# A change to a kernel

A Trainium2 kernel in raw Bass. Each change is traced through the code before it is run; then its result is given, and at the end why.

## The inputs

From the reference program:

~~~python
D_MODEL = 2048
BATCH = 1
SEQ = 256
DEPTH = 1
ATT_HEADS = 16
ATT_KV_HEADS = 2
HEAD_DIM = 64
ATT_WIDTH = ATT_HEADS * HEAD_DIM
KV_WIDTH = ATT_KV_HEADS * HEAD_DIM
GROUP = ATT_HEADS // ATT_KV_HEADS
WINDOW = 128
BLOCK = 128
ROT_DIM = HEAD_DIM // 4
ROPE_THETA = 500000.0
HG_HEADS = 8
HG_EXPAND = 128
HG_HEAD_V = 128
HG_F_WIDTH = HG_HEADS * HG_EXPAND
HG_V_WIDTH = HG_HEADS * HG_HEAD_V
CHUNK = 64
N_LB = DEPTH + 1
FFN_HIDDEN = ((8 * D_MODEL // 3 + 255) // 256) * 256
N_MOD = 6
IN_COLS = ATT_WIDTH + 2 * KV_WIDTH + 2 * HG_F_WIDTH + 2 * HG_V_WIDTH + 2 * D_MODEL
EPS = 1e-6
MIX_WIDTH = D_MODEL
HEAD_DIM_2 = 128
ATTN_WIDTH = MIX_WIDTH // 2
ATTN_HEADS = ATTN_WIDTH // HEAD_DIM_2
POOL_WIDTH = MIX_WIDTH - ATTN_WIDTH
POOL_WINDOWS = (2, 4, 8, 16)
POOL_GROUPS = len(POOL_WINDOWS)
POOL_GROUP_WIDTH = POOL_WIDTH // POOL_GROUPS
IN_WIDTH = 3 * ATTN_WIDTH + POOL_WIDTH
MOBA_BLOCK = 256
MOBA_TOPK = 3
Q_CHUNK = 64
REL_BUCKETS = 32
REL_MAX_DIST = 1024
NEG = -1e30
def setup_inputs(seed=0):
    out = dict(first_inputs(seed))
    for name, value in second_inputs(seed + 1).items():
        if name != "x":
            out[name + "_2"] = value
    return out
def setup_inputs(seed=0):
    import zlib
    import numpy as np
    out = dict(_drawn_inputs(seed))
    spreads = {}
    factors = {'attn_sinks': 2.972,
     'hg_lower_bounds': 3.87,
     'hg_norm': 3.149,
     'attn_norm_g_2': 5.415,
     'q_norm_g_2': 8.0,
     'k_norm_g_2': 8.0,
     'ffn_norm_g_2': 4.986,
     'conv_b_2': 8.0}
    for name, (base, spread) in spreads.items():
        noise = np.random.default_rng([zlib.crc32(name.encode()), seed]).standard_normal(out[name].shape)
        drawn = base * np.exp(spread * noise) if base else spread * noise
        out[name] = __import__('jax').numpy.asarray(drawn.astype(out[name].dtype))
    for name, factor in factors.items():
        out[name] = (out[name] * factor).astype(out[name].dtype)
    return out
~~~

## The kernel

This version passes the check below. Parts that the changes do not touch are left out, as marked.

~~~python
import math
import numpy as np
import concourse.bass as bass
from concourse import mybir
from contextlib import ExitStack
F32 = mybir.dt.float32
R32 = mybir.dt.float32r
BF16 = mybir.dt.bfloat16
I32 = mybir.dt.int32
ALU = mybir.AluOpType
ACT = mybir.ActivationFunctionType
AX = mybir.AxisListType
ds = bass.ds
P = 128
S = 256
D = 2048
DT = D // P
HEADS1, KV1, HD1 = 16, 2, 64
ROT = HD1 // 4
THETA = 500000.0
HGH = 8
CH = 64
LEVELS = (32, 16, 8, 4, 2, 1)
HID = 5632
HIDT = HID // P
HEADS2 = 8
BUCKETS, MAX_DIST = 32, 1024
WINDOWS = (2, 4, 8, 16)
EPS = 1e-6
NEG = -1e30
TINY = 1e-19
KC = 4
CW = 256
RING = 4
# ... lines 35 to 40 stand in the diff
                  ("g_post_ffn", DT), ("sinks", HEADS1), ("lb0", HGH), ("lb1", HGH), ("hg_norm", 1),
                  ("attn_norm_g_2", DT), ("q_norm_g_2", 1), ("k_norm_g_2", 1), ("pool_scale_2", 8),
                  ("ffn_norm_g_2", DT), ("conv_w_2", 3 * 2 * HIDT), ("conv_b_2", 2 * HIDT)):
    PAR[_name] = (_n, _n + _w)
    _n += _w
NPAR = _n
CON = {}
_n = 0
for _name, _w in (("ident", P), ("flip", P), ("rope_swap", P), ("kv_pick", 2 * P),
                  ("inv_freq", 1), ("band_mask", 3 * P), ("chunk_scan", S)):
    CON[_name] = (_n, _n + _w)
    _n += _w
NCON = _n
HANKEL_W = 3 * P
def constants():
    con = np.zeros((P, NCON), np.float32)
    p = np.arange(P)
    def put(name, a):
        con[:, CON[name][0]:CON[name][1]] = a.reshape(P, -1)
    put("ident", np.eye(P))
    put("flip", np.eye(P)[::-1])
# ... lines 62 to 91 left out
    scan = np.ones((P, S))
# ... lines 93 to 103 left out
class Job:
    def __init__(self, name, iters, groups, ada=()):
        self.name, self.iters, self.groups, self.ada = name, iters, groups, list(ada)
        self.chunks = [g[2] // KC for g in groups]
        self.offs = [sum(self.chunks[:n]) for n in range(len(groups))]
        self.n = sum(self.chunks)
# ... lines 110 to 112 left out
        self.at = [p + sum(a < p for a in self.ada) for p in range(self.n)]
        assert iters == 1 or (self.per % RING == 0 and self.n % RING == 0 and len(groups) % 2 == 0)
    def ada_at(self, k):
        p = self.ada[k]
        return self.at[p] + 1 + (k - self.ada.index(p))
def two_block_kernel(nc, xT, params, cons, level_in, count_in, hot_in, rel_bias, pos, w_ada, w_in, w_attn, w_hgrn, w_out,
                     w_ffn_in, w_ffn_out, w_in2, pool_w, w_out2, w_up, w_down, out, stop_after=None):
    ctx = ExitStack()
    with ctx:
# ... lines 122 to 132 left out
        par = place("par", [P, NPAR])
        con = place("con", [P, NCON])
        ones = place("ones", [P, P])
# ... lines 136 to 140 left out
        mod = place("mod", [P, 6 * DT])
        coef = place("coef", [P, 4, DT])
# ... lines 143 to 149 left out
        X = place("X", [P, DT, 2 * S], R32)
        mx, mx1, negm, den, es = [place(n, [P, 2, 4]) for n in ("mx", "mx1", "negm", "den", "es")]
        lbc = place("lbc", [P, 6, HGH])
        REG = cursor[0]
        KB = 1024
        first_acc = place("first_acc", [P, 2, ADA_CB], at=REG)
        stage = [place(f"stage{n}", [P, ADA_CB], at=REG + ((8 + 4 * n) if n < 8 else (56 + 4 * n)) * KB)
                 for n in range(STAGES)]
# ... lines 158 to 215 left out
                                              ("negm2", [P, 2, 4], F32), ("den2", [P, 2, 4], F32))
        PW = S + 16
        dve_pads = seq(REG + 80 * KB, *[(n, [P, 2, PW], F32) for n in ("pa", "pb_", "pc")])
        pool_pads = seq(REG + 68 * KB, *[(n, [P, 2, PW], F32) for n in ("ga", "gb", "gc")])
        pwt = place("pwt", [P, 4, 2, S], at=REG + 60 * KB)
        pful = place("pful", [P, 8, S], at=REG + 68 * KB)
        hank_dram = nc.dram_tensor("hank_dram", (HEADS2, HANKEL_W), F32, kind="Internal")
        psg = ctx.enter_context(nc.psum_tensor("psg", [P, 4, 512], F32))
        pss = ctx.enter_context(nc.psum_tensor("pss", [P, 4, 512], F32))
        def sem(name):
            return ctx.enter_context(nc.semaphore(name))
        landed = [sem(f"landed{n}") for n in range(RING)]
        raw_used = sem("raw_used")
        hi_ready = sem("hi_ready")
        pe_chunk = sem("pe_chunk")
        half_ready = sem("half_ready")
        ps_free = sem("ps_free")
        par_in, con_in, x_in, misc_in = sem("par_in"), sem("con_in"), sem("x_in"), sem("misc_in")
        ones_set = sem("ones_set")
        x_back = sem("x_back")
# ... lines 236 to 242 stand in the diff
        gate_ready, full_ready, fhi_ready, opnd_ready = sem("gate_ready"), sem("full_ready"), sem("fhi_ready"), sem("opnd_ready")
        sq_ready, ss_ready, rs_ready, nrm_full, nrm_hi, nrm_out = [sem(n) for n in
            ("sq_ready", "ss_ready", "rs_ready", "nrm_full", "nrm_hi", "nrm_out")]
        y_ready = sem("y_ready")
        out_done = sem("out_done")
        S1 = {n: sem("a1_" + n) for n in ("trig", "tab", "swap", "kr", "dup", "dupo", "vt", "vo", "qswap", "qr",
                                          "s", "mx", "e", "es", "pn", "pt", "pto", "pv", "hi", "lo", "kv_now", "step")}
        SH = {n: sem("hg_" + n) for n in ("act", "prep", "ln", "cp", "d", "exp", "pr", "vt", "vo", "sa", "sb", "ma", "mb",
                                          "sc", "sco", "o", "oo", "sq", "ss", "rs", "full", "hi", "lo", "lbm", "lbe")}
        S2 = {n: sem("a2_" + n) for n in ("sq", "ss", "rs", "qk", "vt", "vo", "row", "rowo", "dr", "hk", "s", "mx", "e",
                                          "pn", "pt", "pto", "pv", "ao", "hi", "lo", "mix", "mixp", "step", "pw", "pwm", "pfu", "phi", "plo")}
        gate_half, level_ld = sem("gate_half"), sem("level_ld")
        local, hl, mul_done, add_done, cmid = [sem(n) for n in ("dve_local", "hg_local", "mul_done", "add_done", "cmid")]
        SC = {n: sem("cv_" + n) for n in ("zero", "aff", "acc")}
        def col(i, c0, step):
            return c0 + i * step
        def wide(W, k0, kt, c0, step=0):
            return (W.rearrange("(k p) n -> p k n", p=P), k0, kt, c0, step)
        GATE_A, GATE_H = NP1 * P, NP1 * P + D
        def spread(n):
# ... lines 263 to 285 left out
        ADA_FIRST = 4
        r, h, G, m = RING, 0, 0, ADA_FIRST
        for n, j in enumerate(jobs):
            j.r0, j.h0, j.G0, j.m0 = r, h, G, m
            j.next = jobs[n + 1] if n + 1 < len(jobs) else None
            j.prev = jobs[n - 1] if n else None
            r += j.iters * j.per
            h += j.iters * j.n
            G += j.iters * len(j.groups)
            m += j.iters if j.ada else 0
        J = {j.name: j for j in jobs}
        def landing(j, i, k):
            return j.r0 + i * j.per + k
        def slot_of(j, k):
            return (j.r0 + k) % RING
        def landed_at(j, i, k):
            return 16 * ((j.r0 + k) // RING + 1) + i * (16 * j.per // RING)
        def ahead(j, i, p, final):
            q = p + RING
            if q < j.n:
                return j, i, q
# ... lines 307 to 312 stand in the diff
            if q >= RING:
                return landing(j, i, j.at[q - RING])
            if not is_first(i):
                return landing(j, i - 1, j.at[j.n - RING + q])
            if j.prev is None:
                return q
            return landing(j.prev, j.prev.iters - 1, j.prev.at[j.prev.n - RING + q])
        def group_no(j, i, g):
            return j.G0 + i * len(j.groups) + g
        def bank_of(j, g):
            return 2 * ((j.G0 + g) % 2)
        def chunks_done(j, i, g):
            return j.h0 + i * j.n + j.offs[g] + j.chunks[g]
        def sums_done(j, i, g):
            return group_no(j, i, g) + 2
        def all_sums(j):
            return sums_done(j, j.iters - 1, len(j.groups) - 1)
        def w_src(j, i, q):
            g, c = j.where[q]
            W, k0, kt, c0, step = j.groups[g]
            return W[:, k0 + c * KC:k0 + (c + 1) * KC, ds(c0 + i * step, CW)]
# ... lines 334 to 356 left out
        if stop_after is not None:
            RUN = RUN[:RUN.index(stop_after) + 1] if stop_after in RUN else []
# ... lines 359 to 368 left out
        def pooled(eng, step, g, pads):
# ... lines 370 to 374 left out
            src, dst, width = a, b, 1
            for _ in range(g + 1):
                step(eng.tensor_tensor(dst[:, :, 2 * width - 1:], src[:, :, 2 * width - 1:],
                                       src[:, :, width - 1:PW - width], ALU.add))
                src, dst, width = dst, (c if dst is b else b), 2 * width
            cnt = inv_count[:, g * S:(g + 1) * S][:, None, :].broadcast_to((P, 2, S))
            step(eng.tensor_tensor(a[:, :, 16:], src[:, :, 16:], cnt, ALU.mult))
            return eng.tensor_tensor(p2, a[:, :, 16:], p2, ALU.subtract)
        block = ctx.enter_context(nc.Block())
        def P_(name, a=0, b=None):
            lo, hi = PAR[name]
            return par[:, lo + a:(hi if b is None else lo + b)]
        def C_(name, a=0, b=None):
            lo, hi = CON[name]
            return con[:, lo + a:(hi if b is None else lo + b)]
        @block.sync
        def _(sp):
            sp.dma_start(par[:, :], params).then_inc(par_in, 16)
            ada_v = w_ada.rearrange("(k p) n -> p k n", p=P)
            def first_weights(q):
# ... lines 395 to 402 stand in the diff
                if n == 9:
                    sp.dma_start(con[:, :], cons).then_inc(con_in, 16)
                if live and n in (2 * DT + 2, 2 * DT + 6):
                    first_weights(0 if n == 2 * DT + 2 else 1)
            for q in (2, 3) if live else ():
                first_weights(q)
            def load(j, i, k, src, flat_=False):
                s = slot_of(j, k)
                sp.wait_ge(raw_used, landing(j, i, k) - RING + 1)
                if not is_static(i):
                    sp.sem_inc(sp_parted, 1)
                dst = raw[:, s, :, :].rearrange("p k n -> p (k n)") if flat_ else raw[:, s, :, :]
                sp.dma_start(dst, src).then_inc(landed[s], 16)
            def job_turn(j, i, final):
                for p in range(j.n):
                    nxt = ahead(j, i, p, final)
                    if nxt:
                        load(j, i, j.at[p], w_src(*nxt))
                    for k, a in enumerate(j.ada):
                        if a == p:
                            load(j, i, j.ada_at(k), ada_v[:, k, ds((j.m0 + i) * ADA_CB, ADA_CB)], True)
            for j in live:
                all_turns(sp, j, job_turn)
# ... lines 426 to 430 left out
        def _(pool):
            pool.dma_start(pos_i[:, :], bcast_rows(pos)).then_inc(misc_in, 16)
            def ada_pairs(acc, hl_, m, used):
                pool.wait_ge(raw_used, used)
                nc.gpsimd.tensor_tensor(acc[:, 0, :], acc[:, 0, :], acc[:, 1, :], ALU.add).then_inc(ada_pair, 1)
                pool.wait_ge(ada_pair, m + 1 - ADA_FIRST)
                pool.sem_inc(pool_parted, 1)
# ... lines 438 to 445 left out
            pool.wait_ge(mod_ready, 2)
# ... lines 447 to 485 left out
        def _(act):
# ... lines 487 to 491 left out
            def apart():
                act.sem_inc(act_parted, 1)
# ... lines 494 to 544 left out
            def norm_operand(fullb):
                for q in range(4):
                    act.wait_ge(nrm_full, 4 * opn[0] + q + 1)
                    nc.scalar.activation(X[:, 4 * q:4 * q + 4, 0:S], fullb[:, 4 * q:4 * q + 4, :], ACT.Copy
                                         ).then_inc(nrm_hi, 1)
                opn[0] += 1
            act.wait_ge(ones_set, 1)
# ... lines 552 to 558 left out
            def first_operand(q):
                act.wait_ge(mod_ready, q // 2 + 1)
                for t in range(4 * q, 4 * q + 4):
                    ins = nc.scalar.activation(X[:, t, 0:S], x1[:, t, :], ACT.Identity, scale=coef[:, 0, t:t + 1],
                                               bias=mod[:, t:t + 1])
# ... lines 564 to 630 left out
            if runs("m1"):
                act.preload_act_table_set("natural_log_exp_and_others")
                act.wait_ge(S1["lo"], 5)
                act.sem_inc(SH["oo"], 1)
# ... lines 635 to 696 left out
            def conv_after(j, k0):
                def after(i, g):
# ... lines 699 to 701 left out
                    for a in range(2):
                        o = PAR["conv_w_2"][0] + 2 * 2 * HIDT + t0 + a
                        ob = PAR["conv_b_2"][0] + t0 + a
                        nc.scalar.activation(cacc[:, g, a, :], cu[:, g, a, 2:], ACT.Identity,
                                             scale=par[:, ds(2 * i + o, 1)], bias=par[:, ds(2 * i + ob, 1)]
# ... lines 707 to 730 left out
            if runs("in2"):
# ... lines 732 to 770 left out
                nc.scalar.activation(X[:, 0:8, 0:S], proj2[:, V2:V2 + 8, :], ACT.Copy).then_inc(S2["hi"], 1)
                act.wait_ge(S2["pwm"], 1)
                for t in range(8):
                    ins = nc.scalar.activation(pful[:, t, :], pss[:, t // 2, (t % 2) * S:(t % 2 + 1) * S], ACT.Copy,
                                               scale=P_("pool_scale_2", t, t + 1))
                ins.then_inc(S2["pfu"], 1)
                act.wait_ge(S2["pfu"], 1)
                nc.scalar.activation(X[:, 8:16, 0:S], pful[:, :, :], ACT.Copy).then_inc(S2["phi"], 1)
# ... lines 779 to 789 left out
        def _(dve):
# ... lines 791 to 796 left out
            def here(ins):
                ins.then_inc(local, 1)
                ln[0] += 1
                dve.wait_ge(local, ln[0])
# ... lines 801 to 805 left out
            def take_sum(j, i, g, dst):
                b = bank_of(j, g)
                dve.wait_ge(half_ready, group_no(j, i, g) + 1)
                nc.vector.tensor_tensor(dst, psg[:, b:b + 2, 0:CW], half[:, b // 2, :, :], ALU.add).then_inc(ps_free, 1)
            def ada_step(acc, s, landed_n, used_n, k):
                w = raw[:, s, :, :].rearrange("p k n -> p (k n)")
                ck = P_("c", k, k + 1)
# ... lines 813 to 817 left out
                else:
                    nc.vector.scalar_tensor_tensor(acc[:, k % 2, :], w, ck, acc[:, k % 2, :], ALU.mult, ALU.add
                                                   ).then_inc(raw_used, 1)
            def ada_result(m):
                dve.wait_ge(ada_mm, m + 1)
                nc.vector.tensor_tensor(mod[:, ds(m * 8, 8)], pss[:, 3, 496:512:2],
                                        par[:, ds(m * 8 + PAR["b_ada"][0], 8)], ALU.add).then_inc(ada_out, 1)
            def job(j, dest, after=None, side=None, acc=None):
                def turn(j, i, final):
                    for p in range(j.n):
# ... lines 828 to 835 left out
                        for k, a in enumerate(j.ada):
                            if a == p:
                                n = j.ada_at(k)
                                if k == 0:
                                    dve.wait_ge(ada_mm, j.m0 + i)
# ... lines 841 to 855 left out
            def norm_operand(src, fullb, A, B):
                k = nrm[0]
                dve.wait_ge(rs_ready, rsn[0])
                for q in range(4):
                    t = slice(4 * q, 4 * q + 4)
                    here(nc.vector.tensor_tensor(fullb[:, t, :], src[:, t, :], mid(rstd[:, :], 4), ALU.mult))
                    for a in range(4):
                        n = 4 * q + a
                        ins = nc.vector.tensor_scalar(fullb[:, n, :], fullb[:, n, :], A[:, n:n + 1],
                                                      B[:, n:n + 1] if B is not None else None,
                                                      ALU.mult, ALU.add if B is not None else ALU.bypass)
                    ins.then_inc(nrm_full, 1)
                    dve.wait_ge(nrm_hi, 4 * k + q + 1)
                    nc.vector.tensor_tensor(X[:, t, S:2 * S], fullb[:, t, :], X[:, t, 0:S].bitcast(F32), ALU.subtract
                                            ).then_inc(nrm_out, 1)
                nrm[0] += 1
            rsn = [0]
            def mid(ap, n):
                return ap[:, None, :].broadcast_to((P, n, ap.shape[-1]))
            def last(ap, n):
                return ap[..., None].broadcast_to(tuple(ap.shape) + (n,))
            nc.vector.memset(eps_col[:, 0:1], EPS).then_inc(ps_free, 1)
            nc.vector.memset(eps_col[:, 1:2], TINY).then_inc(SH["mb"], 1)
            nc.vector.memset(ones[:, :], 1.0).then_inc(ones_set, 1)
            dve.wait_ge(ones_set, 1)
            nc.vector.tensor_copy(ones_r[:, :], ones[:, 0:2]).then_inc(ones_set, 1)
            dve.wait_ge(par_in, 16)
            def first_block(n, between={}):
# ... lines 884 to 893 stand in the diff
                        ins = nc.vector.tensor_scalar(acc, stage[s][:, :], ck, None, ALU.mult)
                    else:
                        ins = nc.vector.scalar_tensor_tensor(acc, stage[s][:, :], ck, acc, ALU.mult, ALU.add)
                    ins.then_inc(stage_used, 1)
                    if k in between:
                        between[k]()
# ... lines 900 to 906 stand in the diff
                dve.wait_ge(ada_out, n + 1)
                t0 = 8 * (n // 2)
                here(nc.vector.scalar_tensor_tensor(coef[:, 0, t0:t0 + 8], mod[:, DT + t0:DT + t0 + 8], 1.0,
                                                    P_("g_pre_mix", t0, t0 + 8), ALU.add, ALU.mult))
            def first_shift(n):
                first_result(n)
                dve.wait_ge(ada_out, n + 1)
                dve.sem_inc(mod_ready, 1)
            def first_full(q):
                for t in range(4 * q, 4 * q + 4):
                    ins = nc.vector.tensor_scalar(sq1[:, t, :], x1[:, t, :], coef[:, 0, t:t + 1], mod[:, t:t + 1],
                                                  ALU.mult, ALU.add)
                here(ins)
            def first_low(q):
                t = slice(4 * q, 4 * q + 4)
                dve.wait_ge(nrm_hi, q + 1)
                nc.vector.tensor_tensor(X[:, t, S:2 * S], sq1[:, t, :], X[:, t, 0:S].bitcast(F32), ALU.subtract
                                        ).then_inc(nrm_out, 1)
            first_block(0)
            dve.wait_ge(con_in, 16)
            nc.vector.tensor_copy(ident_bf[:, :], C_("ident")).then_inc(S1["lo"], 1)
            nc.vector.tensor_copy(band_bf[:, :], C_("band_mask")).then_inc(ones_set, 1)
            here(nc.vector.tensor_tensor(lbc[:, 0, :], P_("lb0"), P_("lb1"), ALU.max))
            here(nc.vector.tensor_tensor(lbc[:, 1, :], P_("lb0"), lbc[:, 0, :], ALU.subtract))
            nc.vector.tensor_tensor(lbc[:, 2, :], P_("lb1"), lbc[:, 0, :], ALU.subtract).then_inc(SH["lbm"], 1)
            dve.wait_ge(misc_in, 16)
            here(nc.vector.tensor_copy(ang[:, :], pos_i[:, :]))
            here(nc.vector.tensor_scalar(ang[:, :], ang[:, :], C_("inv_freq"), None, ALU.mult))
            here(nc.vector.tensor_scalar(turn_[:, :], ang[:, :], 1.0 / (2 * math.pi), 12582912.0, ALU.mult, ALU.add))
            here(nc.vector.tensor_scalar(turn_[:, :], turn_[:, :], 12582912.0, None, ALU.subtract))
            c1 = 6.28125
            c2 = float(np.float32(np.round((2 * math.pi - c1) * 2 ** 20) / 2 ** 20))
            c3 = 2 * math.pi - c1 - c2
            for cc in (c1, c2, c3):
                here(nc.vector.scalar_tensor_tensor(ang[:, :], turn_[:, :], -cc, ang[:, :], ALU.mult, ALU.add))
            here(nc.vector.tensor_scalar(red[:, :], ang[:, :], 3.1415925, -3.1415925, ALU.min, ALU.max))
            nc.vector.scalar_tensor_tensor(turn_[:, :], red[:, :], -1.0, red[:, :], ALU.mult, ALU.min).then_inc(S1["trig"], 1)
            dve.wait_ge(S1["trig"], 1)
            nc.vector.tensor_scalar(turn_[:, :], turn_[:, :], math.pi / 2, None, ALU.add).then_inc(S1["trig"], 1)
            M = lambda k: mod[:, k * DT:(k + 1) * DT]
            def unit_x():
                dve.wait_ge(rs_ready, 1)
                for q in range(4):
                    t = slice(4 * q, 4 * q + 4)
                    here(nc.vector.tensor_tensor(x1[:, t, :], x1[:, t, :], mid(rstd[:, :], 4), ALU.mult))
            def bounds():
                dve.wait_ge(SH["lbe"], 1)
                here(nc.vector.tensor_tensor(lbc[:, 3, :], lbc[:, 1, :], lbc[:, 2, :], ALU.add))
                here(nc.vector.reciprocal(lbc[:, 3, :], lbc[:, 3, :]))
                here(nc.vector.tensor_tensor(lbc[:, 4, :], lbc[:, 1, :], lbc[:, 3, :], ALU.mult))
                here(nc.vector.tensor_scalar(lbc[:, 5, :], lbc[:, 4, :], -1.0, 1.0, ALU.mult, ALU.add))
# ... lines 958 to 967 stand in the diff
            first_shift(3)
            first_full(2)
            first_low(2)
            if live:
                split_first(3)
            first_full(3)
            first_low(3)
            rsn[0] += 1
            nrm[0] += 1
            if runs("kv"):
                job(J["kv"], lambda i, g: proj[:, KA:KA + 2, :])
                def side(i, p, final):
                    if final and p == 1:
                        here(nc.vector.tensor_tensor(kr[:, :], proj[:, KA, :], cosk[:, :], ALU.mult))
                        dve.wait_ge(S1["swap"], 1)
                        here(nc.vector.tensor_tensor(ang[:, :], pss[:, 0, 0:S], sink_[:, :], ALU.mult))
                        nc.vector.tensor_tensor(kr[:, :], kr[:, :], ang[:, :], ALU.add).then_inc(S1["kr"], 1)
                job(J["qa"], lambda i, g: proj[:, ds(4 * i + 2 * g, 2), :], None, side)
            if runs("hg"):
                SN = 7
                sn = [0]
                def side(b, p, final):
# ... lines 990 to 995 left out
                    sk = par[:, ds(4 * b + PAR["sinks"][0], 4)]
                    if p == 1:
# ... lines 998 to 1002 left out
                        nc.vector.tensor_tensor(qr[:, :, :], q_cos[:, :, :], q_sin[:, :, :], ALU.add).then_inc(S1["qr"], 1)
                    if p == 5:
                        dve.wait_ge(S1["s"], b + 1)
                        nc.vector.tensor_reduce(mx[:, 0, :], pss[:, :, 0:P], AX.X, ALU.max)
                        step(nc.vector.tensor_reduce(mx[:, 1, :], pss[:, :, P:3 * P], AX.X, ALU.max))
                        step(nc.vector.tensor_tensor(mx1[:, :, :], mx[:, :, :], mid(sk, 2), ALU.max))
                        step(nc.vector.tensor_scalar(negm[:, :, :], mx1[:, :, :], -1.0, None, ALU.mult))
                        nc.vector.tensor_tensor(es[:, :, :], negm[:, :, :], mid(sk, 2), ALU.add).then_inc(S1["mx"], 1)
                    if p == 8:
                        dve.wait_ge(S1["es"], b + 1)
                        step(nc.vector.tensor_tensor(den[:, :, :], den[:, :, :], es[:, :, :], ALU.add))
# ... lines 1014 to 1022 left out
                def after(i, g):
                    if g == 1:
                        dve.wait_ge(SH["act"], 3 * i + 2)
                        for a in range(2):
                            t = proj[:, ds(2 * i + FH + a, 1), :]
                            ins = nc.vector.tensor_scalar(t, t, lbc[:, 5, ds(2 * i + a, 1)], lbc[:, 4, ds(2 * i + a, 1)],
                                                          ALU.mult, ALU.add)
                        ins.then_inc(SH["prep"], 1)
                job(J["hg"], lambda i, g: proj[:, ds((QH, FH, IH, GH)[g] + 2 * i, 2), :], after, side, ada_acc2)
            if runs("m1"):
# ... lines 1033 to 1037 left out
                def side(i, p, final):
# ... lines 1039 to 1045 left out
                    if q == 0:
                        f = proj[:, ds(FH + h, 1), :].rearrange("p a s -> p (a s)")
                        dve.wait_ge(SH["o"], h + 1)
                        nc.vector.tensor_scalar(hg_k[:, :], f, -1.0, 1.0, ALU.mult, ALU.add)
                        dve.wait_ge(SH["ln"], h + 1)
                        step(nc.vector.tensor_tensor_scan(cum, C_("chunk_scan"), hg_l[:, :], 0.0, ALU.mult, ALU.add))
# ... lines 1052 to 1073 left out
                    if q == 4:
                        for a, (s_, m_) in enumerate((("sa", "ma"), ("sb", "mb"))):
# ... lines 1076 to 1079 left out
                            nc.vector.tensor_reduce(s_ab[:, a, :], masked[:, :, :].rearrange("p l s -> p s l"), AX.X, ALU.add
# ... lines 1081 to 1084 left out
                def after(i, g):
                    n = 2 * i + g // 2
                    d = proj[:, ds(2 * n, 2), :]
                    if g % 2 == 0:
                        dve.wait_ge(gate_ready, n + 1)
                        nc.vector.tensor_scalar(d, d, 0.5, 0.5, ALU.mult, ALU.add).then_inc(gate_half, 1)
# ... lines 1091 to 1096 left out
                here(nc.vector.scalar_tensor_tensor(flat(hfull), flat3(proj[:, IH:IH + 8, :]), P_("hg_norm"), flat(hrs),
# ... lines 1098 to 1102 left out
            if runs("m2"):
                dve.wait_ge(mul_done, 8)
                def after(i, g):
# ... lines 1106 to 1112 left out
                    nc.vector.tensor_tensor(full[:, :, :], u_h[:, :, :], proj[:, ds(2 * n, 2), :], ALU.add).then_inc(full_ready, 1)
# ... lines 1114 to 1117 left out
            def residual(dst, coefs, k, first):
                rsn[0] += 1
                dve.wait_ge(rs_ready, rsn[0])
                for q in range(4):
                    t = slice(4 * q, 4 * q + 4)
                    here(nc.vector.tensor_tensor(y[:, t, :], y[:, t, :], mid(rstd[:, :], 4), ALU.mult))
                    for a in range(4):
                        n = 4 * q + a
                        ins = nc.vector.scalar_tensor_tensor(x_res[:, n, :], y[:, n, :], coefs[:, n:n + 1], x_res[:, n, :],
                                                             ALU.mult, ALU.add)
# ... lines 1128 to 1131 left out
            if runs("out"):
                job(J["out"], to_y(8, 4), acc=ada_acc3)
                dve.wait_ge(ada_out, J["out"].m0 + 2)
                here(nc.vector.scalar_tensor_tensor(coef[:, 1, :], M(4), 1.0, P_("g_pre_ffn"), ALU.add, ALU.mult))
                here(nc.vector.tensor_tensor(coef[:, 2, :], M(2), P_("g_post_mix"), ALU.mult))
                dve.wait_ge(x_back, 16)
                residual(x_res, coef[:, 2, :], 1, True)
                rsn[0] += 1
                norm_operand(x_res, sq, coef[:, 1, :], M(3))
# ... lines 1141 to 1150 left out
            def add_y(j, dst):
                def after(i, g):
                    dve.wait_ge(ps_free, sums_done(j, i, g))
                    d = dst[:, ds(2 * (len(j.groups) * i + g), 2), :]
                    nc.vector.tensor_tensor(d, d, t_g[:, :, :], ALU.add).then_inc(add_done, 1)
# ... lines 1156 to 1158 left out
            if runs("up1a"):
                job(J["up1a"], lambda i, g: (t_g, t_u)[g][:, :, :], swiglu(J["up1a"], 8, 16))
                job(J["dn1a"], to_y(8, 4), acc=ada_acc4)
                dve.wait_ge(ada_out, J["dn1a"].m0 + 2)
                here(nc.vector.tensor_tensor(coef[:, 3, :], M(5), P_("g_post_ffn"), ALU.mult))
                job(J["up1b"], lambda i, g: (t_g, t_u)[g][:, :, :], swiglu(J["up1b"], 20, 28))
                job(J["dn1b"], lambda i, g: t_g[:, :, :], add_y(J["dn1b"], y))
                residual(x_res, coef[:, 3, :], 2, False)
                rsn[0] += 1
                norm_operand(x_res, sq, P_("attn_norm_g_2"), None)
            if runs("in2"):
                job(J["in2"], lambda i, g: proj2[:, ds(4 * i + 2 * g, 2), :])
                def side(i, p, final):
                    if p == 1 and i == 0:
# ... lines 1173 to 1175 left out
                        here(nc.vector.tensor_scalar(den2[:, 0, 0:1], P_("q_norm_g_2"), P ** -0.5, None, ALU.mult))
                    if p == 5:
# ... lines 1178 to 1180 left out
                        gain = P_("k_norm_g_2") if i else den2[:, 0, 0:1]
# ... lines 1182 to 1185 left out
                def side(b, p, final):
                    if p == 3:
                        dve.wait_ge(S2["s"], b + 1)
                        nc.vector.tensor_reduce(mx2[:, 0, :], pss[:, :, 0:P], AX.X, ALU.max)
                        here(nc.vector.tensor_reduce(mx2[:, 1, :], pss[:, :, P:3 * P], AX.X, ALU.max))
                        nc.vector.tensor_scalar(negm2[:, :, :], mx2[:, :, :], -1.0, None, ALU.mult).then_inc(S2["mx"], 1)
                    if p == 6:
                        dve.wait_ge(S2["e"], 4 * b + 4)
                        here(nc.vector.reciprocal(den2[:, :, :], den2[:, :, :]))
# ... lines 1195 to 1200 left out
                for g in (2, 3):
                    ins = pooled(nc.vector, here, g, dve_pads)
                    if g == 2:
                        here(ins)
                ins.then_inc(S2["mix"], 1)
                dve.wait_ge(S2["hi"], 1)
                nc.vector.tensor_tensor(X[:, 0:8, S:2 * S], proj2[:, V2:V2 + 8, :], X[:, 0:8, 0:S].bitcast(F32), ALU.subtract
                                        ).then_inc(S2["lo"], 1)
                dve.wait_ge(S2["phi"], 1)
                nc.vector.tensor_tensor(X[:, 8:16, S:2 * S], pful[:, :, :], X[:, 8:16, 0:S].bitcast(F32), ALU.subtract
                                        ).then_inc(S2["plo"], 1)
            if runs("out2"):
                job(J["out2"], lambda i, g: t_g[:, :, :], add_y(J["out2"], x_res))
                rsn[0] += 1
                norm_operand(x_res, sq, P_("ffn_norm_g_2"), None)
            def conv(j, k0, f0, g0):
                def after(i, g):
                    t0 = (24 if j.name == "up2b" else 0) + (HIDT if g else 0)
                    n = 4 * (k0 + i) + 2 * g
                    for tap_ in (1, 0):
                        for a in range(2):
                            if tap_ == 1:
                                dve.wait_ge(SC["aff"], n + a + 1)
                            o = PAR["conv_w_2"][0] + tap_ * 2 * HIDT + t0 + a
                            ins = nc.vector.scalar_tensor_tensor(cacc[:, g, a, :], cu[:, g, a, tap_:tap_ + CW],
                                                                 par[:, ds(2 * i + o, 1)], cacc[:, g, a, :],
                                                                 ALU.mult, ALU.add)
# ... lines 1228 to 1239 left out
            if runs("up2a"):
                here(nc.vector.memset(cu[:, :, :, 0:2], 0.0))
                job(J["up2a"], lambda i, g: cu[:, g, :, 2:], conv(J["up2a"], 0, 30, 38))
                job(J["dn2a"], to_y(4, 2))
                here(nc.vector.memset(cu[:, :, :, 0:2], 0.0))
                job(J["up2b"], lambda i, g: cu[:, g, :, 2:], conv(J["up2b"], 12, 42, 50))
                job(J["dn2b"], lambda i, g: t_g[:, :, :], add_y(J["dn2b"], y))
                for q in range(4):
                    t = slice(4 * q, 4 * q + 4)
                    nc.vector.tensor_tensor(x_res[:, t, :], x_res[:, t, :], y[:, t, :], ALU.add).then_inc(y_ready, 1)
        @block.tensor
        def _(pe):
            def mm(out_, l, r_, start=True, stop=True):
                return nc.tensor.matmul(out_, l, r_, start=start, stop=stop)
            def ada_sum(acc, m):
                for t in range(8):
                    for a in range(2):
                        ins = mm(pss[:, 3, 496 + 2 * t:498 + 2 * t], acc[:, a, t * P:(t + 1) * P], ones_r[:, :],
                                 a == 0, a == 1)
                ins.then_inc(ada_mm, 1)
            def job(j, xs, ready=None, side=None, acc=None):
                def turn(i):
                    for p in range(j.n):
# ... lines 1263 to 1269 left out
                        for k in range(KC):
                            kk = c * KC + k
                            for t in range(2):
# ... lines 1273 to 1275 left out
                                if kk < kt - 1:
                                    mm(o, hi, x[:, kk, :], kk == 0, False)
                                    ins = mm(o[:, 0:S], lo, x[:, kk, 0:S], False, False)
                                else:
                                    mm(o[:, 0:S], lo, x[:, kk, 0:S], False, False)
                                    ins = mm(o, hi, x[:, kk, :], False, True)
# ... lines 1282 to 1286 left out
                def ada_block(m):
                    pe.wait_ge(ada_split, m + 1 - ADA_FIRST)
                    pe.wait_ge(ada_out, m)
# ... lines 1290 to 1295 left out
                def side(i, p):
                    if i == 1 and p == j.n // 2:
                        norm_sum(sqb, (0, 1))
                    if i == 1 and p == j.n - 2:
                        norm_sum(sqb, (2,))
                return side
            def norm_sum(sqb, qs=range(4)):
                pe.wait_ge(ones_set, 1)
                for q in qs:
                    pe.wait_ge(sq_ready, 4 * nrm[0] + q + 1)
                    for a in range(4):
                        t = 4 * q + a
                        ins = mm(pss[:, 0, 0:S], ones[:, :], sqb[:, t, :], t == 0, t == DT - 1)
                if qs[-1] == 3:
                    ins.then_inc(ss_ready, 1)
                    nrm[0] += 1
            nop = [0]
            def x_ready():
                k = nop[0]
                nop[0] += 1
                def ready(g, c):
# ... lines 1317 to 1333 stand in the diff
            if runs("kv"):
                pe.wait_ge(con_in, 16)
# ... lines 1336 to 1342 stand in the diff
                        return
                    if p == 0:
                        mm(pss[:, 0, 0:S], C_("rope_swap"), proj[:, KA, :]).then_inc(S1["swap"], 1)
                        for a in range(2):
                            ins = nc.tensor.transpose(pss[:, 2, a * P:(a + 1) * P], proj[:, VA, a * P:(a + 1) * P], C_("ident"))
                        ins.then_inc(S1["vt"], 1)
                    if p == 2:
                        pe.wait_ge(S1["kr"], 1)
                        for g in range(2):
                            mm(pss[:, 1, g * S:(g + 1) * S], C_("kv_pick", g * P, (g + 1) * P), kr[:, :]).then_inc(S1["dup"], 1)
                job(J["qa"], lambda g: X, None, side)
            if runs("hg"):
                pe.wait_ge(S1["dupo"], 1)
                pe.wait_ge(S1["vo"], 1)
                def side(b, p):
                    if p == 0:
                        mm(pss[:, 1, :], C_("rope_swap"), proj[:, ds(2 * b, 2), :].rearrange("p a s -> p (a s)")
                           ).then_inc(S1["qswap"], 1)
                    if p == 4:
                        pe.wait_ge(ada_out, b + J["hg"].m0)
                        pe.wait_ge(S1["lo"], b + 1)
                        pe.wait_ge(S1["qr"], b + 1)
                        pe.wait_ge(S1["kv_now"], b + 1)
                        for hh in range(4):
                            rows = slice(HD1 * (hh % 2), HD1 * (hh % 2) + HD1)
                            for a, (lo_, hi_) in enumerate(((0, P), (P, 3 * P))):
                                o = pss[:, hh, lo_:hi_]
                                mm(o, ident_bf[:, :], band_bf[:, lo_:hi_], True, False)
                                ins = mm(o, qr[rows, hh // 2, a * P:(a + 1) * P], kd_now[rows, 0:hi_ - lo_], False, True)
# ... lines 1372 to 1379 left out
                    if p == 13:
                        pe.wait_ge(S1["pto"], b + 1)
                        for hh in range(4):
# ... lines 1383 to 1385 left out
                            mm(o[:, 0:P], v0, probs_t[:, hh, 0:P])
                            mm(o[:, P:S], v0, probs_t[:, hh, P:2 * P], True, False)
                            ins = mm(o[:, P:S], v1, probs_t[:, hh, 2 * P:3 * P], False, True)
                        ins.then_inc(S1["pv"], 1)
                job(J["hg"], lambda g: X, None, side, ada_hl2)
            if runs("m1"):
                pe.wait_ge(S1["lo"], 5)
                pe.wait_ge(ada_out, J["hg"].m0 + 4)
                def side(i, p):
# ... lines 1395 to 1401 left out
                    if q == 3:
                        pe.wait_ge(SH["vo"], h + 1)
                        pe.wait_ge(SH["pr"], h + 1)
                        for a, s_ in enumerate(("sa", "sb")):
                            c = slice(a * P, (a + 1) * P)
                            for n in range(8):
                                l, r_ = (Rk[:, n, c], Pq[:, n, c]) if n < 7 else (hg_k[:, c], hg_q[:, c])
                                ins = mm(pss[:, 2 * a + n // 4, (n % 4) * P:(n % 4 + 1) * P], l, r_)
                            ins.then_inc(SH[s_], 1)
                    if q == 5:
                        pe.wait_ge(SH["ma"], h + 1)
                        mm(pss[:, 0, 0:P], r_c[:, :], p_c[:, :]).then_inc(SH["sc"], 1)
                        pe.wait_ge(SH["sco"], h + 1)
                        pe.wait_ge(SH["mb"], h + 2)
                        mm(pss[:, 2, 0:P], v_rows[:, 0, :], s_ab[:, 0, :])
                        mm(pss[:, 2, P:S], v_rows[:, 0, :], s_c[:, :], True, False)
                        mm(pss[:, 2, P:S], v_rows[:, 1, :], s_ab[:, 1, :], False, True).then_inc(SH["o"], 1)
                job(J["m1"], lambda g: attn_x if g % 2 else X, None, side)
                pe.wait_ge(SH["oo"], HGH + 1)
                pe.wait_ge(SH["sq"], 1)
                for n in range(4):
                    ins = mm(pss[:, n, :], ones[:, :], hsq[:, 2 * n:2 * n + 2, :].rearrange("p a s -> p (a s)"))
                ins.then_inc(SH["ss"], 1)
            if runs("m2"):
# ... lines 1426 to 1428 left out
                job(J["m2"], lambda g: hgrn_x if g % 2 else X, ready)
# ... lines 1430 to 1434 left out
            if runs("out"):
                pe.wait_ge(SH["rs"], 1)
                job(J["out"], lambda g: merged, operand_ready(0), early_sum(J["out"], sq_mix), ada_hl3)
                pe.wait_ge(ada_out, J["out"].m0 + 2)
# ... lines 1439 to 1441 left out
            if runs("up1a"):
                job(J["up1a"], lambda g: X, x_ready())
                job(J["dn1a"], lambda g: hid, operand_ready(8), None, ada_hl4)
                job(J["up1b"], lambda g: X)
# ... lines 1446 to 1449 left out
            if runs("in2"):
                job(J["in2"], lambda g: X, x_ready())
                def side(i, p):
                    if p == 0 and i == 0:
                        pe.wait_ge(misc_in, 48)
                        mm(pss[0:HEADS2, 0, 0:S], relb[0:BUCKETS, :], hot[0:BUCKETS, :]).then_inc(S2["row"], 1)
                    if p == 2:
# ... lines 1457 to 1461 left out
                        for n in range(4):
                            t = 8 * i + 2 * n
                            ins = mm(pss[:, n, :], ones[:, :], sq2[:, t:t + 2, :].rearrange("p a s -> p (a s)"))
                        ins.then_inc(S2["ss"], 1)
                job(J["in2v"], lambda g: X, None, side)
                def weighted_values(b):
                    pe.wait_ge(S2["pto"], b + 1)
                    for hh in range(4):
# ... lines 1470 to 1472 left out
                        mm(o[:, 0:P], v0, probs2_t[:, hh, 0:P])
                        mm(o[:, P:S], v0, probs2_t[:, hh, P:2 * P], True, False)
                        ins = mm(o[:, P:S], v1, probs2_t[:, hh, 2 * P:3 * P], False, True)
                    ins.then_inc(S2["pv"], 1)
                def side(b, p):
# ... lines 1478 to 1488 left out
                    if p == 2:
# ... lines 1490 to 1495 left out
                        for hh in range(4):
                            h = 4 * b + hh
                            for a, (lo_, hi_) in enumerate(((0, P), (P, 3 * P))):
                                o = pss[:, hh, lo_:hi_]
                                mm(o, C_("flip"), hank[:, h, P * (1 - a):S], True, False)
                                ins = mm(o, proj2[:, Q2 + h, a * P:(a + 1) * P], proj2[:, K2 + h, 0:hi_ - lo_], False, True)
# ... lines 1502 to 1509 left out
                job(J["in2p"], lambda g: X, None, side)
# ... lines 1511 to 1515 left out
                for g in range(4):
                    for n in range(2):
                        for k in range(2):
                            ins = mm(pss[:, g, n * S:(n + 1) * S], pwt[:, g, k, n * P:(n + 1) * P], proj2[:, P2 + 2 * g + k, :],
                                     k == 0, k == 1)
                ins.then_inc(S2["pwm"], 1)
            if runs("out2"):
# ... lines 1523 to 1527 left out
                job(J["out2"], lambda g: X, ready)
                norm_sum(sq)
            if runs("up2a"):
                job(J["up2a"], lambda g: X, x_ready())
                job(J["dn2a"], lambda g: hid, operand_ready(30))
                job(J["up2b"], lambda g: X)
                job(J["dn2b"], lambda g: hid, operand_ready(42))
def kernel(**inputs):
# ... lines 1536 to 1541 left out
    packed = {
        "c": cols(f["c"][0], DT), "b_ada": cols(f["b_ada"][0], 6 * DT), "g_pre_mix": cols(f["g_pre_mix"][0], DT),
# ... lines 1544 to 1552 left out
    arrays = {
        "xT": np.ascontiguousarray(f["x"][0].T), "params": np.concatenate([packed[n] for n in PAR], axis=1),
# ... lines 1555 to 1561 left out
    ins = {}
# ... lines 1563 to 1570 left out
~~~

## The check

Each version is built for the chip and then run in the instruction-level simulator with its race detector on. The run must end, and the outputs must be finite and agree with the reference within bounds. A version can fail by a data race, a semaphore race, a deadlock, NaN or inf, wrong values, a read of memory that it has not written, or a refusal by the build. The simulator fills memory that was never written with NaN and refuses most reads of bytes that still belong to an earlier tile.

## Change 1, to the kernel above

~~~diff
--- before.py
+++ after.py
@@ -35,6 +35,8 @@
 ADA_CB = 1024
 STAGES = 12
 FIRST_BLOCKS = (2, 0, 3, 1)
+FIRST_PE = tuple(n * 16 + k for n in range(4) for k in range(16) if k % 2 and (k < 15 or n == 3))
+FIRST_DVE = tuple(n for n in range(64) if n not in FIRST_PE)
 PAR = {}
 _n = 0
 for _name, _w in (("c", DT), ("b_ada", 6 * DT), ("g_pre_mix", DT), ("g_post_mix", DT), ("g_pre_ffn", DT),
@@ -236,7 +238,7 @@
         ada_pair, ada_half, ada_split = sem("ada_pair"), sem("ada_half"), sem("ada_split")
         ada_mm, ada_out = sem("ada_mm"), sem("ada_out")
         staged = [sem(f"staged{n}") for n in range(STAGES)]
-        stage_used, mod_ready = sem("stage_used"), sem("mod_ready")
+        stage_used, stage_summed, mod_ready = sem("stage_used"), sem("stage_summed"), sem("mod_ready")
         dve_chain = sem("dve_chain")
         act_chain = sem("act_chain")
         act_parted, sp_parted, pool_parted = sem("act_parted"), sem("sp_parted"), sem("pool_parted")
@@ -307,6 +309,8 @@
             if not final:
                 return j, i + 1, q - j.n
             return (j.next, 0, q - j.n) if j.next is not None else None
+        def first_terms(n):
+            return 1 + sum(at // DT == n for at in FIRST_PE)
         def half_slot(j, q):
             return (j.h0 + q) % RING
         def landing_of(j, i, q):
@@ -395,8 +399,11 @@
                 sp.dma_start(raw[:, q, :, :], w_src(jobs[0], 0, q)).then_inc(landed[q], 16)
             for n in range(ADA_FIRST * DT):
                 m, k, s = FIRST_BLOCKS[n // DT], n % DT, n % STAGES
-                if n >= STAGES:
-                    sp.wait_ge(stage_used, n - STAGES + 1)
+                before = n - STAGES
+                if before in FIRST_DVE:
+                    sp.wait_ge(stage_used, FIRST_DVE.index(before) + 1)
+                if before in FIRST_PE:
+                    sp.wait_ge(stage_summed, FIRST_PE.index(before) + 1)
                 sp.dma_start(stage[s][:, :], ada_v[:, k, m * ADA_CB:(m + 1) * ADA_CB]).then_inc(staged[s], 16)
                 if n == 5:
                     sp.dma_start(x1[:, :, :], xT.rearrange("(t p) s -> p t s", p=P)).then_inc(x_in, 16)
@@ -884,10 +891,12 @@
                 for k in range(DT):
                     at = n * DT + k
                     s = at % STAGES
+                    if at not in FIRST_DVE:
+                        continue
                     if k == 0 and n >= 2:
                         dve.wait_ge(ada_mm, n - 1)
                     if k >= 1:
-                        dve.wait_ge(stage_used, at)
+                        dve.wait_ge(stage_used, FIRST_DVE.index(at))
                     dve.wait_ge(staged[s], 16 * (at // STAGES + 1))
                     ck, acc = P_("c", k, k + 1), first_acc[:, n % 2, :]
                     if k == 0:
@@ -900,7 +909,10 @@
             def first_result(n):
                 m = FIRST_BLOCKS[n]
                 dve.wait_ge(ada_mm, n + 1)
-                nc.vector.tensor_tensor(mod[:, m * 8:m * 8 + 8], pss[:, 3, 496:512:2], P_("b_ada", m * 8, m * 8 + 8), ALU.add
+                dve.wait_ge(stage_summed, sum(at < (n + 1) * DT for at in FIRST_PE))
+                terms = pss[:, 2 + n % 2, 0:16 * first_terms(n)].rearrange("p (j t z) -> p t j z", t=8, z=2)[:, :, :, 0]
+                here(nc.vector.tensor_reduce(coef[:, 2, 0:8], terms, AX.X, ALU.add))
+                nc.vector.tensor_tensor(mod[:, m * 8:m * 8 + 8], coef[:, 2, 0:8], P_("b_ada", m * 8, m * 8 + 8), ALU.add
                                         ).then_inc(ada_out, 1)
             def first_scale(n):
                 first_result(n)
@@ -958,10 +970,10 @@
                 dve.wait_ge(S1["tab"], 2)
                 here(nc.vector.tensor_scalar(cosq[:, :], cosk[:, :], HD1 ** -0.5, None, ALU.mult))
                 here(nc.vector.tensor_scalar(sinq[:, :], sink_[:, :], HD1 ** -0.5, None, ALU.mult))
-            first_block(1, {4: lambda: first_scale(0), 6: unit_x, 10: bounds})
+            first_block(1, {4: lambda: first_scale(0), 8: unit_x, 12: bounds})
             splits = (lambda: split_first(0), lambda: split_first(1)) if live else (lambda: None,) * 2
-            first_block(2, {4: lambda: first_shift(1), 6: lambda: first_full(0), 7: lambda: first_low(0),
-                            9: lambda: first_full(1), 10: lambda: first_low(1), 12: splits[0], 14: splits[1]})
+            first_block(2, {4: lambda: first_shift(1), 6: lambda: first_full(0), 8: lambda: first_low(0),
+                            10: lambda: first_full(1), 12: lambda: first_low(1), 14: splits[0], 15: splits[1]})
             first_block(3, {4: lambda: first_scale(2)})
             if live:
                 split_first(2)
@@ -1317,17 +1329,36 @@
                     if g == 0 and c < 4:
                         pe.wait_ge(nrm_out, 4 * k + c + 1)
                 return ready
+            def first_terms_of(n, ats):
+                for at in ats:
+                    pe.wait_ge(staged[at % STAGES], 16 * (at // STAGES + 1))
+                    j = FIRST_PE.index(at) - sum(b // DT < n for b in FIRST_PE)
+                    c2 = par[:, PAR["c"][0] + at % DT:PAR["c"][0] + at % DT + 2]
+                    for t in range(8):
+                        o = 16 * j + 2 * t
+                        ins = mm(pss[:, 2 + n % 2, o:o + 2], stage[at % STAGES][:, t * P:(t + 1) * P], c2)
+                    ins.then_inc(stage_summed, 1)
+            def first_sum(n):
+                pe.wait_ge(stage_used, sum(at < (n + 1) * DT for at in FIRST_DVE))
+                for t in range(8):
+                    o = 16 * (first_terms(n) - 1) + 2 * t
+                    ins = mm(pss[:, 2 + n % 2, o:o + 2], first_acc[:, n % 2, t * P:(t + 1) * P], ones[:, 0:2])
+                return ins
+            def first_own(n):
+                return [at for at in FIRST_PE if at // DT == n]
+            def first_ada(n):
+                if n >= 2:
+                    pe.wait_ge(ada_out, n - 1)
+                first_terms_of(n, first_own(n))
+                first_sum(n).then_inc(ada_mm, 1)
+            pe.wait_ge(par_in, 16)
+            pe.wait_ge(ones_set, 2)
+            first_ada(0)
             norm_sum(sq1)
-            def first_ada(n):
-                pe.wait_ge(stage_used, (n + 1) * DT)
-                if n:
-                    pe.wait_ge(ada_out, n)
-                for t in range(8):
-                    ins = mm(pss[:, 3, 496 + 2 * t:498 + 2 * t], first_acc[:, n % 2, t * P:(t + 1) * P], ones[:, 0:2])
-                ins.then_inc(ada_mm, 1)
-            pe.wait_ge(ones_set, 2)
-            for n in range(3):
+            for n in (1, 2):
                 first_ada(n)
+            pe.wait_ge(ada_out, 2)
+            first_terms_of(3, first_own(3)[:4])
             pe.sem_inc(S1["pv"], 1)
             pe.sem_inc(SH["sb"], 1)
             pe.sem_inc(SH["o"], 1)
@@ -1336,7 +1367,9 @@
                 pe.wait_ge(ones_set, 3)
                 def side(i, p):
                     if p == 1:
-                        first_ada(3)
+                        first_terms_of(3, first_own(3)[4:7])
+                        first_sum(3).then_inc(ada_mm, 1)
+                        first_terms_of(3, first_own(3)[7:])
                 job(J["kv"], lambda g: X, x_ready(), side)
                 def side(i, p):
                     if is_first(i):
~~~

### Trace

1. The hunks in order.
 - Constants: `FIRST_PE` and `FIRST_DVE` split the 64 first-stage tiles.
 - Semaphores: `stage_summed` is added.
 - `first_terms(n)` is added; it counts the 16-column groups in a PSUM bank.
 - Sync: slot reuse waits on `stage_used` or `stage_summed`, by the owner of tile `n - 12`.
 - DVE `first_block`: PE tiles are skipped and the `stage_used` wait is renumbered.
 - `first_result`: reduces `pss[:, 2 + n % 2, ...]` into `coef[:, 2, 0:8]`, then adds the bias.
 - `between` keys move.
 - PE: new term matmuls in `pss` banks 2 and 3; `norm_sum(sq1)` moves after `first_ada(0)`; block 3 is split between the prologue and the `kv` side.

2. The sets. For blocks 0 to 2, odd k below 15 gives 7 PE tiles each: 1..13, 17..29, 33..45. Block 3 gives 8: 49, 51, 53, 55, 57, 59, 61, 63. That makes 29 PE tiles and 35 DVE tiles (9, 9, 9, 8). `first_terms` is 8, 8, 8, 9. Every tile is in exactly one set.

3. Are callbacks lost by the `continue`, which skips `if k in between`? Block 1 keys are 4, 8, 12; block 2 keys are 4, 6, 8, 10, 12, 14, 15; block 3 key is 4. Even k always belongs to DVE, and at = 47 (block 2, k = 15) fails `k < 15 or n == 3`, so DVE owns it. All callbacks run, in the old relative order.

4. Arithmetic of a term. `mm(pss[:, 2 + n % 2, o:o + 2], stage[...][:, t * P:(t + 1) * P], c2)` gives, per output partition, the sum over partitions of weight times `c` column k, with column k+1 as a by-product. For at = 63, k = 15, `c2` ends on the first `b_ada` column, which the parameter DMA wrote, and only z = 0 is read. `first_sum` adds the DVE accumulator times ones in group j = 7 (8 for block 3). Do the j indices collide? Block 0 uses 0..6; block 1, at = 17, gives index 7 minus 7 = 0; block 3, at = 63, gives 28 - 21 = 7. The view takes t and j with z = 0, shape [128, 8, 8 or 9], and reduces j into [128, 8]. Every read column has been written: 8 * 16 = 128 or 9 * 16 = 144 columns, well within 512.

5. Does the default `start=True` damage neighbours in the bank? The Trainium skill's PSUM page says that the first-matmul flag clears bits over the bank, not data. Each of these matmuls is a complete group that nothing adds to later, so finished groups keep their values.

6. Bank conflicts between PE writes and DVE reads. Block 0 is read in bank 2 after `ada_mm` 1 and `stage_summed` 7, while PE may write bank 3 for block 1. Block 2 returns to bank 2 only past `pe.wait_ge(ada_out, n - 1)` = 1, which the DVE add after the completed reduce raises. Block 3 returns to bank 3 past `pe.wait_ge(ada_out, 2)`. In block 3, `first_sum(3)` raises `ada_mm` to 4 before tile 63's matmuls write bank 3; can DVE read too early? `dve.wait_ge(stage_summed, sum(...))` is 29 there, which includes tile 63. That closes it. `norm_sum` uses bank 0, and `kv` accumulates in `psg`. The `qa` transposes into bank 2 come after all of `kv`, whose chunk 2 needs `nrm_out` 3, produced after `first_shift(3)`.

7. Stage slots. Load n = 12 waits for DVE tile 0; n = 13 waits for PE tile 1, `stage_summed` 1; n = 59 waits for at = 47, `FIRST_DVE.index(47) + 1` = 27; n = 63 waits for tile 51, index 22, value 23. PE issues its tiles in `FIRST_PE` order: 7, 7, 7, 4, 3, 1. The increment sits on the eighth matmul, and the skill's TensorE page has matmuls completing in program order, so a count covers every read of the slot. Each consumer waits `16 * (at // STAGES + 1)`, and the next DMA on that slot's semaphore starts only after the consumption, so no increments mix.

8. DVE counters. At at = 2 the wait is `FIRST_DVE.index(2)` = 1, after tile 0; at = 62 waits 34. `first_acc` is chained. Blocks 2 and 3 overwrite an accumulator half after `ada_mm` 1 and 2, which `first_sum` raised on its last matmul. `first_sum` waits 9, 18, 27, 35, the correct cumulative counts.

9. Deadlock at the start. Could `norm_sum`, now behind block 0, starve something? Block 0 needs only parameters, `ones` and stages on DVE and PE; it has no callback. The x DMA is issued at n = 5, the con DMA at n = 9. DVE block 1 reaches `first_scale(0)` with `ada_mm` 1, then `unit_x` waiting on `rs_ready`, which follows `norm_sum`. PE then waits for tiles 17 on; load 28 needs DVE tile 16, and load 29 needs PE tile 17, which PE reaches after `norm_sum`. The printed ACT lines show no wait on PE work later than that; lines 552 to 558 are left out.

10. Middle and end. DVE block 2, k = 4 needs `ada_mm` 2, whose `stage_used` 18 is complete by then. `first_shift(1)` raises `mod_ready`, ACT raises `nrm_hi`, and `first_low(0)` proceeds. First weights are issued at n = 34 and 38, needing tiles 22 and 26. PE takes 49..55 before `kv`; load 55 needs tile 43, taken in `first_ada(2)`. The last load, 63, needs only 51, so Sync finishes and issues weights 2 and 3 without PE entering the side. DVE block 3 ends at tile 62, then `split_first(2)` has its weights. PE side at p = 1 needs chunk 0, and at most chunk 1, whose `first_low(1)` and splits were done in block 2. It then takes 57, 59, 61, the sum, and 63, which releases `first_shift(3)`. No cycle is seen.

11. Stages are now read by PE during `kv`; can someone overwrite that region? DVE's `first_full(2)` onwards follows `stage_summed` 29, the `kv` results need the PE group end after p = 1, and pool's `mod_ready` 2 comes from `first_shift(3)`. Left-out placements cannot be checked further.

12. `coef[:, 2, 0:8]` as scratch: `here` orders the reduce before the add, and the next use comes after the `ada_out` wait in `first_scale` or `first_shift`. Row 2's real value is written in `out`. `tensor_reduce` has one fp32 PSUM input, which VectorE may read. PE waits on `par_in` and `ones_set` 2 before its first operands. fp32 `stage` as stationary has the same kind of operand as `first_acc`; no SBUF is added, and one semaphore.

13. Weighing: no fault was found. The riskiest new access is DVE's read of bank 3 in `first_result(3)`, since `ada_mm` 4 precedes tile 63's matmuls; `dve.wait_ge(stage_summed, ...)` at 29 closes it. Residual doubt lies in left-out ACT and split lines. The version should pass.

Verdict before the run: it passes the check (chance of passing: 90 in 100).

### Result

The version passed the check. It also gave the right result on a Trainium2 chip.

## Why change 1 passed

A near version failed with a data race:

~~~text
PsumBankConflict: PSUM bank conflict (core 0): DVE READ(pss) and the earlier PE WRITE(pss) both use PSUM bank 7, partitions 0-31, and nothing orders them: the earlier instruction is PE instruction #312 and engine DVE is only synchronized with PE instructions through #224.
Prior Instruction I-8633 :  PE Matmult out=[dt.float32@pss_set+1662:[[2048, 128], [1, 2]]] in=[dt.float32@par_49_set+15:[[603, 128], [1, 2]], dt.float32@stage3_77_set+896:[[1024, 128], [1, 128]]] start_tensor_calc=True stop_tensor_calc=True tile_size=(128, 128) tile_position=(0, 0)  update:S[stage_summed]++1
[cut]
~~~

From that version to this one:

~~~diff
--- before.py
+++ after.py
@@ -910,4 +910,5 @@
                 m = FIRST_BLOCKS[n]
                 dve.wait_ge(ada_mm, n + 1)
+                dve.wait_ge(stage_summed, sum(at < (n + 1) * DT for at in FIRST_PE))
                 terms = pss[:, 2 + n % 2, 0:16 * first_terms(n)].rearrange("p (j t z) -> p t j z", t=8, z=2)[:, :, :, 0]
                 here(nc.vector.tensor_reduce(coef[:, 2, 0:8], terms, AX.X, ALU.add))
@@ -1368,7 +1369,6 @@
                     if p == 1:
                         first_terms_of(3, first_own(3)[4:7])
-                        first_sum(3)
+                        first_sum(3).then_inc(ada_mm, 1)
                         first_terms_of(3, first_own(3)[7:])
-                        pe.sem_inc(ada_mm, 1)
                 job(J["kv"], lambda g: X, x_ready(), side)
                 def side(i, p):
~~~

The riskiest place is block 3's sum in `pss` bank 3. In the `kv` side the code issues `first_sum(3).then_inc(ada_mm, 1)` and only then tile 63's matmuls, which write columns 112 to 127 of that bank. `ada_mm` at 4 therefore does not cover them. The line that does is `dve.wait_ge(stage_summed, sum(at < (n + 1) * DT for at in FIRST_PE))`, which waits for 29 when n = 3; tile 63's eighth matmul carries the 29th increment.

The near version lacked that wait and raised `ada_mm` by `pe.sem_inc(ada_mm, 1)` after tile 63. The PSUM page says an increment by a sequencer instruction can fire while earlier matmuls are in flight; one attached to the matmul fires on completion. That rule decides the case.

The message agrees. PE instruction #312 writes `pss_set+1662`, which is bank 3 of `pss` at column 126 (j = 7, t = 7), from `stage3` and `par` column 15, so at = 63. DVE was synchronized only through #224. The reading instruction is not named; likely it is the `tensor_reduce` in `first_result(3)`.

For blocks 0 to 2, `first_sum` follows every term and carries the increment, so `ada_mm` already suffices there. PE reuses a bank only after `ada_out`.

The trace in hindsight. The forecast was right. Step 6 decided it: it saw that `ada_mm` reaches 4 before tile 63's matmuls, and that the wait for 29 covers them. Recounted and in agreement: 29 and 35 tiles, group indices 0 and 7, cumulative 9, 18, 27, 35, and waits 27 and 23 for loads 59 and 63. Step 9 rested on left-out ACT lines 552 to 558, step 10 on the unprinted order of `side` within a turn, step 11 on left-out placements. The simulator pass settles these doubts for the check, and the right result on the chip agrees.

To carry over. When more matmuls into the same PSUM bank are issued after the increment that announces a sum, and PE does not wait for the reader before them, check that the reader of that bank also waits on a semaphore attached to the last of those matmuls, to a later one or to a drain behind them. A bare `sem_inc` placed after them does not show that they have completed.
